# A change to a kernel

A Trainium2 kernel in Tile. Each change is traced through the code before it is run; then its result is given, and at the end why.

## The inputs

From the reference program:

~~~python
D_MODEL = 2048
BATCH = 1
SEQ = 256
DEPTH = 1
CHUNK = 64
QUERY_BLOCK = 128
SB_HEADS = 8
SB_HEAD_DIM = 128
MLA_HEADS = 8
MLA_NOPE_DIM = 128
MLA_ROPE_DIM = 64
MLA_V_DIM = 128
MLA_Q_RANK = 768
MLA_KV_RANK = 512
N_BRANCHES = 2
D_FF = -(-8 * D_MODEL // (3 * 256)) * 256
ROPE_THETA = 10000.0
NORM_EPS = 1e-6
NEG_INF = -1e30
SB_WIDTH = SB_HEADS * SB_HEAD_DIM
MLA_QK_DIM = MLA_NOPE_DIM + MLA_ROPE_DIM
IN_WIDTHS = [SB_WIDTH, SB_WIDTH, SB_WIDTH, MLA_Q_RANK, MLA_KV_RANK, MLA_ROPE_DIM, N_BRANCHES * D_MODEL]
D_IN = int(sum(IN_WIDTHS))
IN_OFFSETS = [int(o) for o in np.cumsum(IN_WIDTHS)[:-1]]
DA_HEADS = 4
DA_HD = 64
DA_W = DA_HEADS * 2 * DA_HD
SW_HEADS = 8
SW_KV = 2
SW_HD = 64
WINDOW = 128
SW_QW = SW_HEADS * SW_HD
SW_KW = SW_KV * SW_HD
MB_HEADS = 8
MB_HD = 64
MB_W = MB_HEADS * MB_HD
MB_BLOCK = 256
MB_TOPK = 3
MB_CHUNK = 32
Q_BLOCK = 128
N_BUCKETS = 32
MAX_DIST = 128
N_ATT_HEADS = DA_HEADS + SW_HEADS + MB_HEADS
N_BRANCH = 3
D_FF_2 = 5632
CONV_W = 3
def setup_inputs(seed=0):
    out = dict(first_inputs(seed))
    for name, value in second_inputs(seed + 1).items():
        if name != "x":
            out[name + "_2"] = value
    return out
def setup_inputs(seed=0):
    import zlib
    import numpy as np
    out = dict(_drawn_inputs(seed))
    spreads = {}
    factors = {'lam_q1_2': 153.881,
     'lam_k1_2': 2.769,
     'diff_subln_g_2': 18.718,
     'sinks_2': 44.238,
     'pre_mix_g_2': 3.103,
     'post_mix_g_2': 5.252,
     'pre_ffn_g_2': 4.31,
     'post_ffn_g_2': 68.028,
     'conv_b_2': 4.388,
     'lam_q2_2': 8.0,
     'lam_k2_2': 7.381}
    for name, (base, spread) in spreads.items():
        noise = np.random.default_rng([zlib.crc32(name.encode()), seed]).standard_normal(out[name].shape)
        drawn = base * np.exp(spread * noise) if base else spread * noise
        out[name] = __import__('jax').numpy.asarray(drawn.astype(out[name].dtype))
    for name, factor in factors.items():
        out[name] = (out[name] * factor).astype(out[name].dtype)
    return out
~~~

## The kernel

This version passes the check below. Parts that the changes do not touch are left out, as marked.

~~~python
import math
from contextlib import ExitStack
import numpy as np
import concourse.bass as bass
import concourse.bacc as bacc
import concourse.tile as tile
from concourse import mybir
from concourse.bass_utils import run_bass_kernel_spmd
F32 = mybir.dt.float32
F32R = mybir.dt.float32r
BF16 = mybir.dt.bfloat16
I32 = mybir.dt.int32
AF = mybir.ActivationFunctionType
OP = mybir.AluOpType
PSUM = bass.MemoryType.PSUM
P = 128
T = 256
NT = T // P
D = 2048
KD = D // P
FF = 5632
KF = FF // P
EPS = 1e-6
BIG = 1e30
LAM_INIT = 0.8 - 0.6 * math.exp(-0.3 * 0)
MAGIC = 1.5 * 2.0**23
def _two_pi():
    parts, rest = [], 2 * math.pi
    for i in range(4):
        step = 2.0 ** (-9 - 12 * i)
        c = math.floor(rest / step) * step
        parts.append(c)
        rest -= c
    return parts
TWO_PI = _two_pi()
G_BUFS = 64
PIECE = 1024
LOOK_DMA = 7
LOOK_SPLIT = 3
class Groups:
    def __init__(self):
        self.names, self.arrays, self.sizes = {}, {}, {}
    def add(self, key, w, col_groups):
        flat, where, off = [], [], 0
        k = w.shape[0] // P
        w3 = w.reshape(k, P, w.shape[1])
        for cols in col_groups:
            width = sum(b - a for a, b in cols)
            offs = []
            pk = PIECE // width
            for k0 in range(0, k, pk):
                kn = min(pk, k - k0)
                part = np.concatenate([w3[k0 : k0 + kn, :, a:b] for a, b in cols], axis=2)
                flat.append(np.ascontiguousarray(part.transpose(1, 0, 2)).reshape(-1))
                offs.append((off, k0, kn))
                off += P * kn * width
            where.append((width, offs))
        self.arrays["w_" + key] = np.concatenate(flat)
        self.sizes[key] = where
def heads(a, n, step, width, off=0):
    return [(a + i * step + off, a + i * step + off + width) for i in range(n)]
def span(a, n, w=512):
    return [[(a + i * w, a + (i + 1) * w)] for i in range(n)]
def column(v):
    return np.ascontiguousarray(v.reshape(-1, P).T)
def lay_out(x):
# ... lines 67 to 73 left out
    )
    uq = [heads(384 * i, 2, 192, 128) for i in range(4)] + [heads(0, 8, 192, 64, 128)]
    g.add("uq", x["w_uq"][0], uq)
    ukv = [heads(h * 256, 2, 256, 128) for h in (0, 2, 4, 6)] + [heads(h * 256, 4, 256, 128, 128) for h in (0, 4)]
    g.add("ukv", x["w_ukv"][0], ukv)
    g.add("osb", x["w_o_sb"][0], span(0, 8, 256))
    g.add("omla", x["w_o_mla"][0], span(0, 8, 256))
    g.add("out1", x["w_out"][0], span(0, 4))
    both = [[(i * P, i * P + P), (FF + i * P, FF + i * P + P)] for i in range(KF)]
# ... lines 83 to 112 left out
    ]:
        c = column(v)
        where[name] = n
        n += c.shape[1]
        cols.append(c)
    a["colv"] = np.ascontiguousarray(np.concatenate(cols, axis=1))
    a["rows"] = np.ascontiguousarray(
# ... lines 120 to 129 left out
def consts(a):
    i = np.arange(P)
    ident = np.eye(P, dtype=np.float32)
    low = -(i[:, None] >= i[None, :]).astype(np.float32)
    neg1 = -np.ones((P, P), np.float32)
# ... lines 135 to 137 left out
    a["c_mat"] = np.ascontiguousarray(np.concatenate([ident, low, neg1, strict, mla], axis=1).astype(np.float32))
    half = 32
    a["c_freq"] = np.tile(inv_freq(half)[None, :], (P, 1))
    d = 255 - np.arange(384)
# ... lines 142 to 144 left out
    a["c_hot"] = hot
    mask = np.where(d[None, :] >= 0, 0.0, BIG) * np.ones((P, 1))
    mask[4:12] += np.where(d[None, :] >= 128, BIG, 0.0)
    a["c_bmask"] = mask.astype(np.float32)
def inv_freq(half):
    bits = FREQ_BITS
    assert len(bits) == half
    return np.array(bits, np.uint32).view(np.float32)
FREQ_BITS = [
# ... lines 154 to 158 left out
BUCKET_EDGES = [
# ... lines 160 to 162 left out
def rel_bucket(d):
    return np.searchsorted(np.array(BUCKET_EDGES), d, side="right") - 1
class Group:
    def __init__(self, key, idx, act, evac, kind="w", pre=None, hook=None, after=None):
        self.key, self.idx, self.act, self.evac = key, idx, act, evac
        self.kind, self.pre, self.hook, self.after = kind, pre, hook, after
        self.twin = self.of = self.ps = self.started = None
class Net:
    def __init__(self, ctx, tc, dram, sizes, colpos, out):
        self.tc, self.nc = tc, tc.nc
        self.dram, self.sizes, self.colpos, self.out = dram, sizes, colpos, out
        pool = lambda name, bufs, **k: ctx.enter_context(tc.tile_pool(name=name, bufs=bufs, **k))
        self.cpool = pool("c", 1)
        self.wpool = pool("w", 4)
        self.spool = pool("s", 24)
        self.mpool = pool("m", 4)
        self.gpool = pool("g", G_BUFS)
        self.pm = pool("pm", 4, space=PSUM)
        self.pa = pool("pa", 4, space=PSUM)
        self.n = 0
        self.queue, self.active, self.tail = [], [], []
        self.order, self.dma_at, self.split_at = [], 0, 0
        self.raws, self.wts = {}, {}
        self.mg = [None] * 4
    def name(self, s):
        self.n += 1
        return f"{s}_{self.n}"
    def g(self, s="g", dt=F32, shape=(P, 512)):
        return self.gpool.tile(list(shape), dt, tag="g", name=self.name(s))
    def pair(self, s):
        t = self.g(s, F32R)
        return t[:, 0:T], t[:, T : 2 * T], t
    def aux(self, s="aux"):
        return self.pa.tile([P, 512], F32, tag="aux", name=self.name(s))
    def small(self, w=2, s="st"):
        t = self.spool.tile([P, 16], F32, tag="st", name=self.name(s))
        return t[:, 0:w]
    def const(self, shape, s, dt=F32):
        return self.cpool.tile(list(shape), dt, name=s)
    def col(self, name, i):
        c = self.colpos[name] + i
        return self.colv[:, c : c + 1]
    def add_side(self, gens):
        self.queue.extend(gens)
    def step(self, width=2):
        while len(self.active) < width and self.queue:
            self.active.append(self.queue.pop(0))
        if self.active:
            gen = self.active.pop(0)
            try:
                next(gen)
                self.active.append(gen)
            except StopIteration:
                pass
    def drain_side(self):
        self.flush_tail()
        while self.active or self.queue:
            self.step()
    def add_tail(self, gen, after=None):
        self.tail.append((gen, after))
    def tail_step(self):
        old, self.tail = self.tail, []
        for gen, after in old:
            try:
                next(gen)
                self.tail.append((gen, after))
            except StopIteration:
                if after:
                    after()
    def flush_tail(self):
        while self.tail:
            self.tail_step()
    def load_piece(self, i):
# ... lines 236 to 244 left out
        raw = self.wpool.tile([P, PIECE], F32, tag="raw", name=self.name("raw"))
# ... lines 246 to 248 left out
    def load_x(self, j):
        for t in range(NT):
            c = slice(j * 512, (j + 1) * 512)
            self.nc.sync.dma_start(self.res[:, t, c], self.dram["x_nat"][:, t, c])
    def split_piece(self, i):
        raw, n, kn, width = self.raws.pop(i)
        hi = self.wpool.tile([P, PIECE], F32R, tag="hi", name=self.name("hi"))
        lo = self.wpool.tile([P, PIECE], F32R, tag="lo", name=self.name("lo"))
        self.nc.scalar.copy(hi[:, :n], raw[:, :n])
        self.nc.vector.tensor_tensor(lo[:, :n], raw[:, :n], hi[:, :n].bitcast(F32), op=OP.subtract)
        self.wts[i] = tuple(t[:, :n].rearrange("p (k c) -> p k c", k=kn) for t in (hi, lo)) + (width,)
    def load_ahead(self, i):
        while self.dma_at < min(len(self.order), i + LOOK_DMA + 1):
            self.load_piece(self.dma_at)
            self.dma_at += 1
    def split_ahead(self, i):
        while self.split_at < min(len(self.order), i + LOOK_SPLIT + 1):
            self.split_piece(self.split_at)
            self.split_at += 1
    def pieces(self, g):
        return len(self.sizes[g.key][g.idx][1])
    def run(self, groups):
        i = 0
# ... lines 272 to 281 left out
        for i, (g, kp) in enumerate(self.order):
            self.load_ahead(i)
            if kp == 0:
                if g.pre:
                    g.pre()
                g.ps = [self.pm.tile([P, 512], F32, tag="mm", name=self.name("mm")) for _ in range(2)]
                g.started = set()
                slot = 0 if g.hook else slot
            self.split_ahead(i)
            last = kp + 1 == self.pieces(g)
# ... lines 292 to 303 left out
    def hook_of(self, g):
        return g.hook or (g.of.hook if g.of else None)
    def multiply(self, g, kp, wt, last):
        hi, lo, width = wt
        kn, ps = hi.shape[1], g.ps
        k0 = self.sizes[g.key][g.idx][1][kp][1]
        for kk in range(kn):
            xh, xl, both = g.act(k0 + kk)
            end = last and kk == kn - 1
            jobs = []
            nw = width // P if g.kind == "w" else 0
            for n in range(nw):
                cs = slice(n * P, (n + 1) * P)
                jobs.append((n * 512, 2 * T, hi[:, kk, cs], both, False))
                jobs.append((n * 512 + T, T, lo[:, kk, cs], xh, end))
            cn = width - nw * P
            if cn:
                for t in range(NT):
                    ts = slice(t * P, (t + 1) * P)
                    o = t * 512 if g.kind == "a" else 512 + t * cn
                    for w, x in ((hi, xh), (lo, xh), (hi, xl)):
                        jobs.append((o, cn, x[:, ts], w[:, kk, nw * P :], end and x is xl))
            for o, on, lhs, rhs, stop in jobs:
                start = o // 512 not in g.started
                g.started.add(o // 512)
                self.nc.tensor.matmul(
                    ps[o // 512][:, o % 512 : o % 512 + on], lhsT=lhs, rhs=rhs, start=start, stop=stop, skip_group_check=True
                )
class Blocks(Net):
    def setup(self):
        nc, d = self.nc, self.dram
        self.cmat = self.const([P, 768], "cmat")
        self.colv = self.const([P, d["colv"].shape[1]], "colv")
        self.ident = self.cmat[:, 0:128]
        self.low = self.cmat[:, 128:256]
        self.neg1 = self.cmat[:, 256:384]
        self.mla_mask = self.cmat[:, 512:768]
        self.ident_bf = self.const([P, P], "ident_bf", BF16)
        self.strict_bf = self.const([P, P], "strict_bf", BF16)
        self.mhalf = self.const([P, 2], "mhalf")
        self.ones = self.const([P, 1], "ones")
        self.res = self.const([P, NT, D], "res")
        self.rbc = self.const([P, T], "rbc")
        self.rbq = self.const([P, T], "rbq")
        self.sums = self.const([P, NT, 4], "sums")
        self.pos = self.const([P, NT], "pos", I32)
        self.freq = self.g("freq")[:, 0:32]
        nc.scalar.preload_act_table_set("trig_and_small")
        nc.sync.dma_start(self.ident, d["c_mat"][:, 0:128])
        nc.scalar.dma_start(self.colv[:, 0:KD], d["colv"][:, 0:KD])
        nc.gpsimd.dma_start(self.pos, d["pos"])
        nc.gpsimd.dma_start(self.freq, d["c_freq"])
        nc.vector.memset(self.mhalf, -0.5)
        nc.vector.memset(self.ones, 1.0)
        self.idle = self.const([P, P], "idle", BF16)
        nc.vector.memset(self.idle, 0.0)
        self.warm(8)
    def cast_masks(self):
        self.nc.vector.tensor_copy(self.ident_bf, self.ident)
        self.low_r = self.const([P, P], "low_r", F32R)
        self.nc.vector.tensor_copy(self.low_r, self.low)
        self.nc.vector.tensor_copy(self.strict_bf, self.cmat[:, 384:512])
    def warm(self, n):
        ps = self.aux("warm")
        rhs = self.idle[:, None, :].to_broadcast([P, 4, P])
        for _ in range(n):
            self.nc.tensor.matmul(ps.rearrange("p (a b) -> p a b", a=4), lhsT=self.idle, rhs=rhs, start=True, stop=True)
    def rstd(self, ss, n, w=NT):
        y, r = self.small(w), self.small(w, "r")
        self.nc.vector.tensor_scalar(y, ss, 1.0 / n, EPS, op0=OP.mult, op1=OP.add)
        self.nc.gpsimd.tensor_tensor(r, y, self.mhalf[:, 0:w], op=OP.pow)
        return r
    def sum_sq(self, src, acc):
        junk = self.g("junk")
        self.nc.scalar.activation(junk[:, 0 : src.shape[-1]], src, AF.Square, accum_out=acc)
    def stats(self, j):
        for t in range(NT):
            self.sum_sq(self.res[:, t, j * 512 : (j + 1) * 512], self.sums[:, t, j : j + 1])
    def total(self, n):
        ss = self.small()
        self.nc.vector.tensor_reduce(ss, self.sums, axis=mybir.AxisListType.X, op=OP.add)
        return self.rstd(ss, n)
    def diagonal(self, r):
        diag = self.mpool.tile([P, T], F32, tag="m", name=self.name("dg"))
        for t in range(NT):
            self.nc.vector.tensor_scalar(
                diag[:, t * P : (t + 1) * P], self.ident, r[:, t : t + 1], -1.0, op0=OP.mult, op1=OP.mult
            )
        return diag
    def broadcast_r(self, diag, qscale):
        nc = self.nc
        ps = self.aux("rb")
        nc.tensor.matmul(ps[:, 0:T], lhsT=self.neg1, rhs=diag, start=True, stop=True)
        nc.scalar.copy(self.rbc, ps[:, 0:T])
        if qscale is not None:
            nc.vector.tensor_scalar(self.rbq, ps[:, 0:T], qscale, None, op0=OP.mult)
    def split_act(self, dst, src, scale=None):
        nc = self.nc
        hi, lo = dst[0:2]
        if scale is None:
            nc.scalar.copy(hi, src)
            nc.vector.tensor_tensor(lo, src, hi.bitcast(F32), op=OP.subtract)
        else:
            nc.scalar.activation(hi, src, AF.Copy, scale=scale)
            nc.vector.scalar_tensor_tensor(lo, src, scale, hi.bitcast(F32), op0=OP.mult, op1=OP.subtract)
    def normed_tile(self, k, gname):
        ps = self.aux("tr")
        for t in range(NT):
            self.nc.tensor.transpose(ps[:, t * P : (t + 1) * P], self.res[:, t, k * P : (k + 1) * P], self.ident)
        u = self.pair("u")
        self.split_act(u, ps[:, 0:T], self.col(gname, k))
        return u
    def load_rows(self, i):
        self.gain = [self.g("gain") for _ in range(4)]
        for j in range(4):
            src = self.dram["rows"][i : i + 1, j * 512 : (j + 1) * 512].partition_broadcast(P)
            self.nc.gpsimd.dma_start(self.gain[j], src)
    def post_evac(self, j):
        def f(ps):
            tiles = [self.g("mg") for _ in range(NT)]
            for t in range(NT):
                self.sum_sq(ps[t], self.sums[:, t, j : j + 1])
                v = 1 - t
                self.nc.vector.tensor_tensor(tiles[v], ps[v], self.gain[j], op=OP.mult)
            self.gain[j] = None
            self.mg[j] = tiles
        return f
    def residual(self, j, r, t, half=None, dve=True):
        h = self.res[:, t, j * 512 : (j + 1) * 512]
        m = self.mg[j][t]
        if half is not None:
            h, m = (x[:, half * 256 : half * 256 + 256] for x in (h, m))
        if dve:
            self.nc.vector.scalar_tensor_tensor(h, m, r[:, t : t + 1], h, op0=OP.mult, op1=OP.add)
        else:
            self.nc.scalar.activation(m, m, AF.Copy, scale=r[:, t : t + 1])
            self.nc.gpsimd.tensor_tensor(h, h, m, op=OP.add)
    def renorm(self, first, gname, qscale, update=True, twin=None):
        self.u = [None] * KD
        if twin:
            first.twin, twin.of = twin, first
        units = {0: 1, 1: 2, 3: 3} if twin else {0: 1, 2: 2, 4: 3}
        sums = {1: 0, 3: 1, 4: 2, 5: 3}
        def unit(q):
            if update and q == 0:
                for half in range(2):
                    for t in range(NT):
                        self.residual(q, self.rpost, t, half)
            for k in range(4 * q, 4 * q + 4):
                self.u[k] = self.normed_tile(k, gname)
        def pre():
            self.r_ready = False
            if update:
                self.warm(12)
                self.rpost = self.total(D)
            unit(0)
            if not update:
                self.warm(4)
            ready(1)
        def ready(q):
            if update and q < 4:
                self.residual(q, self.rpost, 1, dve=False)
                self.residual(q, self.rpost, 0)
        def late():
            for q in range(4):
                self.stats(q)
                yield
            self.rpre = self.total(D)
            yield from broadcast()
        def broadcast():
            diag = self.diagonal(self.rpre)
            yield
            self.broadcast_r(diag, qscale)
            self.r_ready = True
        def hook(p):
            if p in units:
                unit(units[p])
                ready(units[p] + 1)
            if p == 5 and twin:
                self.add_tail(late())
            if not twin:
# ... lines 485 to 490 left out
        first.pre, first.hook = pre, hook
    def put_o(self, ps, name, scale=None):
        o = self.pair(name)
        self.split_act(o, ps[:, 0:T], scale)
        return o
    def stick_head(self, h):
        nc = self.nc
        q, k = self.sq[h], self.sk[h]
        v = [self.sv[h // 4][t][:, (h % 4) * P : (h % 4) * P + P] for t in range(NT)]
        z = self.aux("z")
        nc.tensor.matmul(z[:, 0:T], lhsT=k[:, 0:P], rhs=q, start=True, stop=False, skip_group_check=True)
        nc.tensor.matmul(z[:, T:384], lhsT=k[:, P:T], rhs=q[:, P:T], start=False, stop=False, skip_group_check=True)
        for c in (0, T):
            nc.tensor.matmul(z[:, c : c + P], lhsT=self.ident_bf, rhs=self.strict_bf, start=False, stop=False, skip_group_check=True)
        zz = z[:, 0:384]
        a = self.g("a")[:, 0:384]
        nc.scalar.activation(a, zz, AF.Abs)
        nc.scalar.activation(a, a, AF.Exp, scale=-1.0)
        nc.scalar.activation(a, a, AF.Ln, bias=self.ones)
        sp = self.g("sp")[:, 0:384]
        nc.vector.scalar_tensor_tensor(sp, zz, 0.0, a, op0=OP.max, op1=OP.add)
        parts = [self.g("sp", F32R)[:, 0:384] for _ in range(2)]
        self.split_act(parts, sp)
        yield
        for x in parts:
            nc.tensor.matmul(zz, lhsT=self.low_r, rhs=x, start=False, stop=False, skip_group_check=True)
        nc.tensor.matmul(z[:, P:T], lhsT=self.neg1, rhs=sp[:, T:384], start=False, stop=True, skip_group_check=True)
        w = self.g("w")[:, 0:384]
        nc.scalar.activation(w, zz, AF.Exp)
        yield
        self.o_sb[h] = self.put_o(self.weigh(v, w), "osb")
    def weigh(self, v, w, ps=None, rows=slice(0, P)):
        nc = self.nc
        ps = self.aux("o") if ps is None else ps
        nc.tensor.matmul(ps[rows, 0:T], lhsT=v[0], rhs=w[:, 0:T], start=True, stop=False, skip_group_check=True)
        nc.tensor.matmul(ps[rows, P:T], lhsT=v[1], rhs=w[:, T:384], start=False, stop=True, skip_group_check=True)
        return ps
    def scores(self, parts, mask, floor=None):
        nc = self.nc
        s = self.aux("s")
        for c, w, qs, start in ((0, T, slice(P, T), True), (T, P, slice(0, P), False)):
            for i, (q, k) in enumerate(parts):
                nc.tensor.matmul(
                    s[:, c : c + w], lhsT=q[:, qs], rhs=k[:, 0:w], start=start and i == 0,
                    stop=i == len(parts) - 1, skip_group_check=True,
                )
        e = self.g("e")
        mn = self.small()
        for i, (c, w) in enumerate(((0, T), (T, P))):
            nc.vector.tensor_tensor_reduce(
                out=e[:, c : c + w], in0=s[:, c : c + w], in1=mask[:, T - w : T], scale=1.0, scalar=3.0e38,
                op0=OP.add, op1=OP.min, accum_out=mn[:, i : i + 1],
            )
        if floor is not None:
            nc.vector.tensor_scalar(mn, mn, floor, None, op0=OP.min)
        sm = self.small()
        for i, (c, w) in enumerate(((0, T), (T, P))):
            nc.scalar.activation(
                e[:, c : c + w], e[:, c : c + w], AF.Exp, bias=mn[:, i : i + 1], scale=-1.0, accum_out=sm[:, i : i + 1]
            )
        return e, mn, sm
    def divide(self, e, c):
        for i, (a, w) in enumerate(((0, T), (T, P))):
            self.nc.vector.tensor_scalar(e[:, a : a + w], e[:, a : a + w], c[:, i : i + 1], None, op0=OP.mult)
    def turn(self, e):
        nc = self.nc
        ps = self.aux("pt")
        for dst, src in ((0, 2), (1, 0), (2, 1)):
            nc.tensor.transpose(ps[:, dst * P : (dst + 1) * P], e[:, src * P : (src + 1) * P], self.ident)
        pt = self.g("pt")[:, 0:384]
        nc.vector.tensor_copy(pt, ps[:, 0:384])
        return pt
    def inverse(self, sm):
        c = self.small()
        self.nc.vector.reciprocal(c, sm)
        return c
    def mla_head(self, h):
        b = slice(64 * (h % 2), 64 * (h % 2) + 64)
        parts = [(self.mq[h], self.mk[h]), (self.mqr[h // 2][b], self.kr[b])]
        e, _, sm = self.scores(parts, self.mla_mask)
        self.divide(e, self.inverse(sm))
        yield
        w = self.turn(e)
        yield
        v = [self.mv[h // 4][t][:, (h % 4) * P : (h % 4) * P + P] for t in range(NT)]
        self.o_mla[h] = self.put_o(self.weigh(v, w), "omla")
    def bias_tile(self, h):
        m = self.mpool.tile([P, T], F32, tag="m", name=self.name("m"))
        src = bass.AP(self.bias.tensor, self.bias.offset + h * P * 384 + 127, [[383, P], [1, T]])
        self.nc.gpsimd.dma_start(m, src)
        return m
    def diff_head(self, h):
        nc = self.nc
        m = self.bias_tile(h)
        yield
        es = []
        for i in range(2):
            b = slice(64 * i, 64 * i + 64)
            e, _, sm = self.scores([(self.dq[h][b], self.dk[h][b])], m)
            c = self.inverse(sm)
            if i == 0:
                self.divide(e, c)
            else:
                cl = self.small()
                nc.vector.tensor_scalar(cl, c, self.nlam, None, op0=OP.mult)
                for j, (a, w) in enumerate(((0, T), (T, P))):
                    nc.vector.scalar_tensor_tensor(
                        es[0][:, a : a + w], e[:, a : a + w], cl[:, j : j + 1], es[0][:, a : a + w], op0=OP.mult, op1=OP.add
                    )
            es.append(e)
            yield
        w = self.turn(es[0])
        yield
        v = [self.dv[t][:, h * P : (h + 1) * P] for t in range(NT)]
        ps = self.aux("on")
        for j, (lhs, val, start) in enumerate(((w[:, 0:P], v[0], True), (w[:, P:T], v[0], False), (w[:, T:384], v[1], False))):
            c = P * min(j, 1)
            nc.tensor.matmul(ps[:, c : c + P], lhsT=lhs, rhs=val, start=start, stop=j != 1, skip_group_check=True)
        ss = self.small()
        for t in range(NT):
            self.sum_sq(ps[:, t * P : (t + 1) * P], ss[:, t : t + 1])
        r = self.rstd(ss, P)
        on = self.g("on")
        for t in range(NT):
            nc.vector.tensor_scalar(on[:, t * P : (t + 1) * P], ps[:, t * P : (t + 1) * P], r[:, t : t + 1], None, op0=OP.mult)
        yield
        po = self.aux("ot")
        for t in range(NT):
            nc.tensor.transpose(po[:, t * P : (t + 1) * P], on[:, t * P : (t + 1) * P], self.ident)
        self.o_a[h] = self.put_o(po, "oa", self.subg)
    def soft_pair(self, qs, ks, masks, vs, out, i, name, floors=None, sinks=None):
        nc = self.nc
        ms = [self.bias_tile(m) for m in masks]
        yield
        es = []
        for j in range(2):
            b = slice(64 * j, 64 * j + 64)
            e, mn, sm = self.scores([(qs[b], ks[b])], ms[j], floors[j] if floors else None)
            if sinks:
                x = self.small()
                nc.scalar.activation(x, mn, AF.Exp, bias=sinks[j])
                nc.vector.tensor_tensor(sm, sm, x, op=OP.add)
            self.divide(e, self.inverse(sm))
            es.append(e)
            yield
        ws = []
        for j in range(2):
            ws.append(self.turn(es[j]))
            yield
        ps = self.aux("o")
        for j in range(2):
            self.weigh(vs[j], ws[j], ps, slice(64 * j, 64 * j + 64))
        out[i] = self.put_o(ps, name)
    def evac_rows(self, store, i, scale=None):
        def f(ps):
            tiles = []
            for t in range(NT):
                o = self.g("nat")
                if scale is None:
                    self.nc.scalar.copy(o, ps[t])
                else:
                    self.nc.scalar.activation(o, ps[t], AF.Copy, scale=self.rpre[:, t : t + 1])
                tiles.append(o)
            store[i] = tiles
        return f
    def gather(self, ps, name, scale=None, n=2):
        nc = self.nc
        low, o = self.g("low"), self.g(name)
        for i in range(n):
            c = slice(i * T, (i + 1) * T)
            a, b = ps[i][:, 0:T], ps[i][:, T : 2 * T]
            if scale is None:
                nc.scalar.copy(low[:, c], b)
                nc.vector.tensor_tensor(o[:, c], a, low[:, c], op=OP.add)
            else:
                nc.scalar.mul(low[:, c], b, scale)
                nc.vector.scalar_tensor_tensor(o[:, c], a, scale, low[:, c], op0=OP.mult, op1=OP.add)
        return o
    def scale_r(self, o, rb, n=2):
        o3 = o[:, 0 : n * T].rearrange("p (n t) -> p n t", n=n)
        self.nc.gpsimd.tensor_tensor(o3, o3, rb[:, None, :].to_broadcast([P, n, T]), op=OP.mult)
    def gathered(self, ps, name, rb, n=2):
        o = self.gather(ps, name, n=n)
        yield
        while not self.r_ready:
            yield
        self.scale_r(o, rb, n)
        return o
    def evac_cols(self, store, i, mult):
        def f(ps):
            if mult is None or isinstance(mult, float):
                o = self.gather(ps, "tr", mult)
            else:
                o = yield from self.gathered(ps, "tr", mult)
            for n in range(2):
                store[2 * i + n] = o[:, n * T : (n + 1) * T]
            store["pair", i] = o
        return f
    def rope_tables(self):
        nc = self.nc
        posf = self.const([P, NT], "posf")
        for _ in range(10):
            yield
        nc.vector.tensor_copy(posf, self.pos)
        self.cast_masks()
        self.trig = self.const([P, 2, NT * 32], "trig")
        r, n, nh = (self.g("rp")[:, 0 : NT * 32] for _ in range(3))
        for t in range(NT):
            nc.vector.tensor_scalar(r[:, t * 32 : (t + 1) * 32], self.freq, posf[:, t : t + 1], None, op0=OP.mult)
        def rounded(dst, src, scale):
            nc.vector.tensor_scalar(dst, src, scale, MAGIC, op0=OP.mult, op1=OP.add)
            nc.vector.tensor_scalar(dst, dst, MAGIC, None, op0=OP.subtract)
        def take(m, c):
            nc.vector.scalar_tensor_tensor(r, m, -c, r, op0=OP.mult, op1=OP.add)
# ... lines 705 to 720 left out
        half = self.const([P, 1], "halfpi")
# ... lines 722 to 725 left out
    def rotate(self, dst, src, t, n):
        nc = self.nc
        a, b = (self.g("ro")[:, 0 : n * 64].rearrange("p (h x j) -> p h x j", h=n, x=2) for _ in range(2))
        for o, which in ((a, 1), (b, 0)):
            f = self.trig[:, which, t * 32 : (t + 1) * 32][:, None, None, :].to_broadcast([P, n, 2, 32])
            nc.vector.tensor_tensor(o, src, f, op=OP.mult)
        nc.vector.tensor_tensor(dst[:, :, 0], a[:, :, 0], b[:, :, 1], op=OP.subtract)
        nc.vector.tensor_tensor(dst[:, :, 1], a[:, :, 1], b[:, :, 0], op=OP.add)
# ... lines 734 to 745 left out
        kr = self.g("kr")
# ... lines 747 to 754 left out
        for _ in range(2):
# ... lines 756 to 768 left out
        ps = self.aux("lt")
        for t in range(NT):
            nc.tensor.transpose(ps[:, t * P : (t + 1) * P], kr[:, t * P : (t + 1) * P], self.ident)
        self.kr = self.const([P, T], "krt")
        nc.scalar.copy(self.kr, ps[:, 0:T])
    def evac_qb(self, ps):
        tiles = []
        for t in range(NT):
            o = self.g("qb")
            self.nc.scalar.activation(o[:, 0:320], ps[t][:, 0:320], AF.Copy, scale=self.rpre[:, t : t + 1])
            tiles.append(o)
        self.lat["qb"] = tiles
    def evac_qrope(self, ps):
        self.qrot = []
        for t in range(NT):
            o = self.g("qrot")
            form = lambda x: x.rearrange("p (h x j) -> p h x j", h=8, x=2)
            self.rotate(form(o), form(ps[t]), t, 8)
            self.qrot.append(o)
    def turn_qrope(self):
        for i in range(4):
            if i % 2 == 0:
                o = self.g("qrt")
                ps = self.aux("qt")
            c = (i % 2) * T
            for t in range(NT):
                self.nc.tensor.transpose(ps[:, c + t * P : c + (t + 1) * P], self.qrot[t][:, i * P : (i + 1) * P], self.ident)
            self.mqr[i] = o[:, c : c + T]
            if i % 2:
                self.nc.scalar.mul(o, ps, -(192.0 ** -0.5))
                yield
    def split_pair(self, src, store, i):
        hi, lo = self.g("hh", F32R), self.g("hl", F32R)
        self.split_act((hi, lo), src)
        for n in range(2):
            c = slice(n * T, (n + 1) * T)
            store[2 * i + n] = (hi[:, c], lo[:, c], None)
    def sigmoids(self, gates, bname, n):
        for p in range(n):
            while ("pair", p) not in gates:
                yield
            for i in (2 * p, 2 * p + 1):
                self.nc.scalar.activation(gates[i], gates[i], AF.Sigmoid, bias=self.col(bname, i))
            if p % 2:
                yield
# ... lines 814 to 824 left out
            nc.gpsimd.tensor_tensor(g, g, gates["pair", p - 8], op=OP.add)
# ... lines 826 to 830 left out
    def swiglu_evac(self, i):
        nc = self.nc
        def f(ps):
            o = yield from self.gathered(ps, "gu", self.rbc)
            yield
            g, u = o[:, 0:T], o[:, T : 2 * T]
            nc.scalar.activation(g, g, AF.Silu)
            yield
            nc.gpsimd.tensor_tensor(g, g, u, op=OP.mult)
            yield
            self.h[i] = self.pair("h")
            self.split_act(self.h[i], g)
        return f
    def conv_evac(self, i):
        nc = self.nc
        def f(ps):
            u = yield from self.gathered(ps, "cu", self.rbc)
            yield
            c = self.g("cc")
            parts = [(KF * n + i, u[:, n * T : (n + 1) * T], c[:, n * T : (n + 1) * T]) for n in range(2)]
            for k, un, cn in parts:
                nc.scalar.activation(cn, un, AF.Identity, bias=self.col("cb", k), scale=self.col("cw2", k))
            yield
            for k, un, cn in parts:
                for s, w in ((1, "cw1"), (2, "cw0")):
                    nc.vector.scalar_tensor_tensor(
# ... lines 857 to 863 left out
            yield
            self.h[i] = self.pair("h")
            self.split_act(self.h[i], g)
        return f
    def ffn(self, key_up, key_dn, evac, gname, row):
        self.h = [None] * KF
        ups = [Group(key_up, i, lambda k: self.u[k], evac(i)) for i in range(KF)]
        self.renorm(ups[0], gname, None, twin=ups[1])
        dns = [Group(key_dn, j, lambda k: self.h[k], self.post_evac(j), "a") for j in range(4)]
        dns[0].pre = lambda: self.load_rows(row)
        return ups + dns
    def mix_out(self, branches, gates, key_out, row):
        self.mix = [None] * KD
        gs = []
        for j in range(8):
            for b, (key, o) in enumerate(branches):
                gs.append(Group(key, j, lambda k, o=o: o[k], self.branch_evac(b, j, len(branches), gates)))
        outs = [Group(key_out, j, lambda k: self.mix[k], self.post_evac(j), "a") for j in range(4)]
        outs[0].pre = lambda: self.load_rows(row)
        return gs, outs
    def block1(self):
        nc = self.nc
        u = lambda k: self.u[k]
        self.lat, self.sv, self.mv = {}, {}, {}
        self.sq, self.sk, self.mq, self.mk, self.mqr = {}, {}, {}, {}, {}
        gates = {}
        self.o_sb, self.o_mla = [None] * 8, [None] * 8
        gs = [
            Group("in1", 0, u, self.evac_rows(self.lat, "qa", 1), "a"),
            Group("in1", 1, u, self.evac_qb, "a"),
            Group("in1", 2, u, self.evac_rows(self.lat, "kv", 1), "a", after=lambda: self.add_side([self.latents()])),
        ]
        self.renorm(gs[0], "pre1", P ** -0.5, update=False)
        gs += [Group("in1", 3 + i, u, self.evac_rows(self.sv, i, 1), "a") for i in range(2)]
        gs += [Group("in1", 5 + i, u, self.evac_cols(self.sq, i, self.rbq)) for i in range(4)]
        gs += [Group("in1", 9 + i, u, self.evac_cols(self.sk, i, self.rbc)) for i in range(4)]
        def stick():
            self.drain_side()
            nc.scalar.preload_act_table_set("natural_log_exp_and_others")
            self.add_side([self.stick_head(h) for h in range(8)])
        ql, kl = (lambda k: self.ql[k]), (lambda k: self.kl[k])
        gs += [Group("uq", i, ql, self.evac_cols(self.mq, i, -(192.0 ** -0.5))) for i in range(4)]
        gs[-4].pre = stick
        gs += [Group("uq", 4, ql, self.evac_qrope, "a", after=lambda: self.add_side([self.turn_qrope()]))]
        gs += [Group("ukv", i, kl, self.evac_cols(self.mk, i, None)) for i in range(4)]
        gs += [Group("ukv", 4 + i, kl, self.evac_rows(self.mv, i), "a") for i in range(2)]
        heads = [self.mla_head(h) for h in range(8)]
        gs[-1].after = lambda: self.add_side(heads + [self.sigmoids(gates, "bg1", 16)])
        gs += [Group("in1", 13 + i, u, self.evac_cols(gates, i, self.rbc)) for i in range(16)]
        mixes, outs = self.mix_out([("osb", self.o_sb), ("omla", self.o_mla)], gates, "out1", 0)
        mixes[0].pre = self.drain_side
        ffn = self.ffn("gu", "dn1", self.swiglu_evac, "ffn1", 1)
        ffn[-2].after = lambda: self.add_side([self.bias_rows()])
        return gs + mixes + outs + ffn
    def bias_rows(self):
        nc, d = self.nc, self.dram
        tab, hot, mask = self.g("tab"), self.g("hot"), self.g("bm")
        self.lams = self.g("lams")[:, 0:264]
        nc.gpsimd.dma_start(self.lams, d["lams"][0:1, :].partition_broadcast(P))
        nc.gpsimd.dma_start(tab[:, 0:P], d["tab"])
        nc.gpsimd.dma_start(hot[:, 0:384], d["c_hot"])
        nc.gpsimd.dma_start(mask[:, 0:384], d["c_bmask"])
        yield
        yield
        ps = self.aux("bias")
        nc.tensor.matmul(ps[:, 0:384], lhsT=tab[:, 0:P], rhs=hot[:, 0:384], start=True, stop=True)
        nc.vector.tensor_tensor(mask[:, 0:384], ps[:, 0:384], mask[:, 0:384], op=OP.add)
        self.bias = self.tc.dram_tile([20, P, 384], F32, name="bias")
        nc.gpsimd.dma_start(self.bias, mask[0:20, None, 0:384].to_broadcast([20, P, 384]))
    def scalars(self):
        nc = self.nc
        lams = self.lams
        s = self.const([P, 4], "lam")
        junk = self.g("junk")
        for i in range(2):
# ... lines 939 to 946 left out
        self.nlam, self.subg = s[:, 2:3], s[:, 3:4]
        self.sinks = self.const([P, 2, 8], "sinks")
        nc.vector.tensor_copy(self.sinks[:, 0], lams[:, 256:264])
        nc.vector.tensor_scalar(self.sinks[:, 1], lams[:, 256:264], -1.0, None, op0=OP.mult)
    def evac_sw(self, ps):
        o = yield from self.gathered(ps, "sw", self.rbc)
        self.swk = o[:, 0:T]
        yield
        sv, p = self.g("sv"), self.aux("sv")
        for t in range(NT):
            c = slice(t * P, (t + 1) * P)
            self.nc.tensor.transpose(p[:, c], o[:, T + t * P : T + (t + 1) * P], self.ident)
        self.nc.scalar.copy(sv[:, 0:T], p[:, 0:T])
        self.swv = [sv[:, t * P : (t + 1) * P] for t in range(NT)]
    def block2(self):
        nc = self.nc
        u = lambda k: self.u[k]
        dq, dk, dv, bq, bk, bv, sq = {}, {}, {}, {}, {}, {}, {}
        self.o_a, self.o_b, self.o_c = [None] * 4, [None] * 4, [None] * 4
        gates = {}
        def diffs():
            self.dq, self.dk, self.dv = dq, dk, dv[0]
            self.scalars()
            self.add_side([self.diff_head(h) for h in range(4)])
        def windows():
            gens = []
            for i in range(4):
                vs = [[self.swv[t][:, 64 * j : 64 * j + 64] for t in range(NT)] for j in range(2)]
                hs = (i, 4 + i)
                gens.append(
                    self.soft_pair(
                        sq[i], self.swk, [4 + h for h in hs], vs, self.o_b, i, "ob",
                        floors=[self.sinks[:, 1, h : h + 1] for h in hs], sinks=[self.sinks[:, 0, h : h + 1] for h in hs],
                    )
                )
            self.add_side(gens)
        def mobas():
            gens = []
            for i in range(4):
                hs = (2 * i, 2 * i + 1)
                vs = [[bv[0][t][:, 64 * h : 64 * h + 64] for t in range(NT)] for h in hs]
                gens.append(self.soft_pair(bq[i], bk[i], [12 + h for h in hs], vs, self.o_c, i, "oc"))
            self.add_side(gens + [self.sigmoids(gates, "bg2", 24)])
        gs = [
            Group("in2", 0, u, self.evac_cols(dq, 0, self.rbq)),
            Group("in2", 1, u, self.evac_cols(dq, 1, self.rbq)),
            Group("in2", 2, u, self.evac_cols(dk, 0, self.rbc)),
            Group("in2", 3, u, self.evac_cols(dk, 1, self.rbc)),
# ... lines 995 to 1009 left out
    def finish(self):
        r = self.total(D)
        for j in range(4):
            for t in range(NT):
                self.residual(j, r, t, dve=t == 0 or j >= 2)
                c = slice(j * 512, (j + 1) * 512)
                self.nc.sync.dma_start(self.out[t * P : (t + 1) * P, c], self.res[:, t, c])
    def build(self):
        self.setup()
        self.add_side([self.rope_tables()])
        groups = self.block1() + self.block2()
        groups[-1].after = self.finish
        self.run(groups)
def kernel(**inputs):
    arrays, sizes, colpos = lay_out({k: np.asarray(v) for k, v in inputs.items()})
    nc = bacc.Bacc("TRN2", target_bir_lowering=False, num_devices=1)
    dram = {
        n: nc.dram_tensor(n, a.shape, mybir.dt.from_np(a.dtype), kind="ExternalInput").ap() for n, a in arrays.items()
    }
    out = nc.dram_tensor("out", (T, D), F32, kind="ExternalOutput").ap()
    with tile.TileContext(nc) as tc, ExitStack() as ctx:
        ctx.enter_context(tc.manual_schedule())
        Blocks(ctx, tc, dram, sizes, colpos, out).build()
    r = run_bass_kernel_spmd(nc, [arrays], core_ids=[0])
    return r.results[0]["out"].reshape(1, T, D)
~~~

## The check

Each version is built for the chip and then run in the instruction-level simulator with its race detector on. The run must end, and the outputs must be finite and agree with the reference within bounds. A version can fail by a data race, a semaphore race, a deadlock, NaN or inf, wrong values, a read of memory that it has not written, or a refusal by the build. The simulator fills memory that was never written with NaN and refuses most reads of bytes that still belong to an earlier tile. Tile gives a tile its slot at its first write; tiles of one tag take their slots in the order in which the code first writes them, while other ready work may be reordered; a deadlock over slots is found when the kernel is built.

## Change 1, to the kernel above

~~~diff
--- before.py
+++ after.py
@@ -184,6 +184,7 @@
         self.order, self.dma_at, self.split_at = [], 0, 0
         self.raws, self.wts = {}, {}
         self.mg = [None] * 4
+        self.norms = 0
     def name(self, s):
         self.n += 1
         return f"{s}_{self.n}"
@@ -357,6 +358,8 @@
         nc.vector.memset(self.ones, 1.0)
         self.idle = self.const([P, P], "idle", BF16)
         nc.vector.memset(self.idle, 0.0)
+        self.idle_r = self.const([P, 512], "idle_r", F32R)
+        nc.vector.memset(self.idle_r.bitcast(F32), 0.0)
         self.warm(8)
     def cast_masks(self):
         self.nc.vector.tensor_copy(self.ident_bf, self.ident)
@@ -368,6 +371,28 @@
         rhs = self.idle[:, None, :].to_broadcast([P, 4, P])
         for _ in range(n):
             self.nc.tensor.matmul(ps.rearrange("p (a b) -> p a b", a=4), lhsT=self.idle, rhs=rhs, start=True, stop=True)
+    def warm_forms(self, which):
+        t = self.idle_r
+        flat = lambda x: x
+        forms = [
+            (t, flat),
+            (t[:, 0:P][:, None, :].to_broadcast([P, 4, P]), lambda x: x.rearrange("p (a b) -> p a b", a=4)),
+            (t.rearrange("p (a b) -> p b a", a=2), lambda x: x.rearrange("p (b a) -> p b a", a=2)),
+            (t.rearrange("p (a b c) -> p b a c", a=2, c=32), lambda x: x.rearrange("p (b a c) -> p b a c", a=2, c=32)),
+            (t.rearrange("p (a b c) -> p b a c", a=2, c=16), lambda x: x.rearrange("p (b a c) -> p b a c", a=2, c=16)),
+            (t.rearrange("p (a b c) -> p b a c", a=4, c=8), lambda x: x.rearrange("p (b a c) -> p b a c", a=4, c=8)),
+            (t.rearrange("p (a b) -> p b a", a=4), lambda x: x.rearrange("p (b a) -> p b a", a=4)),
+            (t[:, 0:256], lambda x: x[:, 0:256]),
+            (t[:, 0:256].rearrange("p (a b) -> p b a", a=2), lambda x: x[:, 0:256].rearrange("p (b a) -> p b a", a=2)),
+            (t[:, 0:384], lambda x: x[:, 0:384]),
+            (self.idle[:, None, :].to_broadcast([P, 4, P]), lambda x: x.rearrange("p (a b) -> p a b", a=4)),
+            (t[:, 0:8][:, None, :].to_broadcast([P, 64, 8]), lambda x: x.rearrange("p (a b) -> p a b", a=64)),
+        ]
+        ps = self.aux("warm")
+        for rhs, out in forms[4 * which : 4 * which + 4]:
+            lhs = self.idle if rhs.dtype == BF16 else t[:, 0:P]
+            for i in range(3):
+                self.nc.tensor.matmul(out(ps), lhsT=lhs, rhs=rhs, start=i == 0, stop=i == 2, skip_group_check=True)
     def rstd(self, ss, n, w=NT):
         y, r = self.small(w), self.small(w, "r")
         self.nc.vector.tensor_scalar(y, ss, 1.0 / n, EPS, op0=OP.mult, op1=OP.add)
@@ -454,7 +479,8 @@
         def pre():
             self.r_ready = False
             if update:
-                self.warm(12)
+                self.warm_forms(self.norms)
+                self.norms += 1
                 self.rpost = self.total(D)
             unit(0)
             if not update:
~~~

### Trace

1. The hunks in order.
   - `self.norms = 0`: a Python counter, no memory.
   - `setup`: a new constant `idle_r`, `[P, 512]` F32R, in pool `c` (bufs 1), zeroed on VectorE through `bitcast(F32)` before `self.warm(8)`.
   - `warm_forms(which)`: twelve moving-operand views, four per call, three matmuls each, into one tile of PSUM tag `aux` (pool `pa`, 4 banks).
   - `renorm.pre`: `self.warm(12)` becomes `self.warm_forms(self.norms)` plus an increment, only where `update` is true.

2. Counter and slice. `block1` calls `renorm(..., update=False)` first, which leaves `norms` at 0. Its `ffn` calls `renorm` with the default `update=True`, so `which` = 0 and forms 0 to 3 are used. Part of `block2` is left out; a projection renorm and a second `ffn` there would give `which` = 1 and 2, so slices 4:8 and 8:12, the end of the list. A further call would give an empty slice and no matmul, not an index error. The count therefore decides nothing here.

3. Shapes, form by form.
   - Form 0 is 512 columns into 512.
   - Form 1 is `[P,4,128]` on both sides.
   - Form 2 has a=2, b=256, so `[P,256,2]` on both sides.
   - Form 3 has a=2, c=32, b=8, so `[P,8,2,32]`.
   - Form 4 has c=16, b=16, so `[P,16,2,16]`.
   - Form 5 has a=4, c=8, b=16, so `[P,16,4,8]`.
   - Form 6 is `[P,128,4]`; form 7 is 256 columns.
   - Form 8 is `[P,128,2]` over 256; form 9 is 384.
   - Form 10 is bf16 `[P,4,128]`; form 11 is `[P,64,8]`, which is 512.
   
   Every output fits one 2 KiB bank, and none has more than three free dims. The stationary operand is `[P,128]` of the matching dtype: `idle` for bf16, `t[:, 0:P]` for F32R. The shapes agree.

4. PSUM state. Each form opens with `start=i == 0`, which clears that bank's bits, and the next two add zero to zero. Could this clear another group's bits? `ps` is its own `aux` tile of `[P, 512]` F32, a whole bank, and two live tiles do not share one. The twelve matmuls are on one engine; the Trainium skill's PSUM page says TensorE writes land in issue order. Nobody reads `ps`, so the columns that the 256- and 384-wide forms leave alone reach no output. The old `warm(12)` also took one `aux` tile at this place, so the slot order of the tag is unchanged.

5. Who writes `idle_r` before its first read? `nc.vector.memset(self.idle_r.bitcast(F32), 0.0)` covers all 512 columns, and every form reads within 0:512. It is the same tile under another dtype, so Tile records VectorE write, then TensorE read, and places the wait. A zero is the same in F32 and F32R. Is an F32R operand written as F32 acceptable to the builder? The passing code always writes such operands under dtype F32R (`low_r` by `tensor_copy`, `hi` by `scalar.copy`). The Trainium skill does not say whether a rounded producer is demanded, so this stays an open risk, not a finding.

6. Neighbours on the engines. The memset sits after that of `idle`, on VectorE, with a disjoint destination. The matmuls precede `self.total(D)`, which runs on VectorE and GpSimd and reads `sums`, unrelated to them. `warm(12)` removes no wait on any data that another line reads.

7. Space, in bytes per partition, since the pools are large.
   - Pool `g`: 64 × 2048 = 131072.
   - Pool `w`: tags `raw`, `hi`, `lo`, each 4 × 4096, so 49152.
   - Pool `s`: 24 × 64 = 1536.
   - Pool `m`: 4 × 1024 = 4096.
   
   Subtotal 185856.

8. Pool `c` before the change. `cmat` 3072, `ident_bf` 256, `strict_bf` 256, `res` 2 × 2048 × 4 = 16384, `rbc` 1024, `rbq` 1024, `idle` 256, `low_r` 512, `trig` 512, `krt` 1024: 24320. The small ones, padded to 32 each, are `mhalf`, `ones`, `sums`, `pos`, `posf`, `halfpi`, `lam`, with `sinks` 64: 288. Together 24608, and the running total is 210464.

9. `colv` has its width set in `lay_out`, partly left out, but printed uses bound it below. `pre1` and `ffn1` take 16 columns each. `sigmoids` reads 32 columns of `bg1` and 48 of `bg2`. `conv_evac` indexes `KF * n + i`, so `cb`, `cw2`, `cw1` and `cw0` take 88 each, 352. That is 464 columns or 1856 bytes. Two more block-two gains of 16 would make it 1984. The old total is thus at least 212320, about 212448 with those gains.

10. The limit. The Trainium skill's SBUF page gives 224 KiB active per partition on trn2, less 16 KiB of DMA descriptor scratch, about 208 KiB or 212992. The passing kernel fits with roughly 500 to 670 bytes left. The printed code agrees with a tight budget: `freq` and `lams` are borrowed from pool `g` instead of being constants.

11. After the change `idle_r` adds 512 × 4 = 2048. The lower bound becomes 214368, which is 1376 above 212992. Does the padding decide it? Dropping it removes 144 bytes, and the sum is still over by 1232. Does anything give space back? `G_BUFS`, the `w` buffers and `idle` are untouched, and the constants' pool stays open to the end in the same `ExitStack`. The left-out lines can only add constants. So the allocation does not fit.

12. Weighing. Shapes, PSUM groups, ordering and initialisation all close. The SBUF sum is over the limit by more than 1 KiB on every schedule, and it is met while building, before any instruction runs. The F32R producer question would also end in the build, were it a fault. The remaining doubt is whether the usable limit is exactly 208 KiB. The forecast is a refusal by the build for lack of SBUF space.

Verdict before the run: the build refuses it (chance of passing: 13 in 100).

### Result

The version was refused by the build.

~~~text
ValueError: Not enough space for pool "g" with 128 kb per partition, max_allocated=0 in MemoryType.SB. There was 126.3125 kb per partition left
  Pool allocated at kernel.py:174
  line 1056, in kernel: with tile.TileContext(nc) as tc, ExitStack() as ctx:
~~~

## Trying a fix

Step 11 found this: the 2048 bytes of `idle_r` overfill the partition. Pool `g` asks for 128 KiB, 64 slots of 2048 bytes; 126.3125 KiB is left, 1728 bytes short. Borrowing a `g` slot inside `warm_forms` keeps every form and needs no constant.

~~~diff
--- before.py
+++ after.py
@@ -359,6 +359,4 @@
         self.idle = self.const([P, P], "idle", BF16)
         nc.vector.memset(self.idle, 0.0)
-        self.idle_r = self.const([P, 512], "idle_r", F32R)
-        nc.vector.memset(self.idle_r.bitcast(F32), 0.0)
         self.warm(8)
     def cast_masks(self):
@@ -373,5 +371,7 @@
             self.nc.tensor.matmul(ps.rearrange("p (a b) -> p a b", a=4), lhsT=self.idle, rhs=rhs, start=True, stop=True)
     def warm_forms(self, which):
-        t = self.idle_r
+        t = self.g("warm", F32R)
+        zeros = self.idle[:, None, :].to_broadcast([P, 4, P])
+        self.nc.vector.tensor_copy(t.rearrange("p (a b) -> p a b", a=4), zeros)
         flat = lambda x: x
         forms = [
~~~

Removing the constant returns 2048 bytes against a shortage of 1728, so 320 remain. The borrowed tile is fully written as F32R before any matmul reads it, like `low_r`, and is free after the last form. New risks are one more short-lived `g` slot among 64 at the start of a renorm, and a form the builder might refuse once space fits. Both look small. Chance of passing: 86 in 100.

The patched version passed the check.

The pass confirms that the pools fit once the constant is gone, and that the forms which the `warm_forms` calls reach pass, the F32R ones on zeros copied into F32R. How many calls `block2` makes rests on left-out lines, and the version was not run on a chip. It cures the fault. It gives up the lasting zero tile: each `warm_forms` call takes a `g` slot and its F32R matmuls wait for a VectorE copy. The memset through `bitcast(F32)` went out with the constant.

## Why change 1 failed

The rule is that the bytes per partition of all SBUF pools open at the same time must fit in usable SBUF; the Trainium skill's SBUF page gives about 208 KiB, and the build enforces the exact remainder. Before the change the large pool fitted with 2048 − 1728 = 320 bytes to spare. Nothing but that margin protected these lines, and any constant wider than it breaks the build.

On a chip. The build refuses this version, so no program exists and nothing reaches a chip.

The trace in hindsight. Step 11 decided it, and its finding is right. Step 10 is false in its number: "roughly 500 to 670 bytes left" should be 320; its total was a lower bound that rests partly on column counts whose layout is left out, and its limit was only about 208 KiB. Step 11's 1376 over is likewise a bound; the true shortage is 1728.

The open F32R question of step 5 is settled only in part. The patched version passed with F32R matmuls whose operand is written as F32R by `tensor_copy`. Whether the first form, a memset through `bitcast(F32)`, would have been accepted is not shown. The usable limit of exactly 208 KiB is not proved.

To carry over. When a change makes an SBUF pool larger, by a new constant, a wider tile or more buffers, sum all SBUF pools open at the same time in bytes per partition and compare the spare with the added bytes, treating a sum that leaves out hidden tiles as a lower bound.
